# A change to a kernel

A Trainium2 kernel in Tile. Each change is traced through the code before it is run; then its result is given, and at the end why.

## The inputs

From the reference program:

~~~python
D_MODEL = 2048
BATCH = 1
SEQ = 256
DEPTH = 1
MLA_HEADS = 8
MLA_Q_RANK = 512
MLA_KV_RANK = 256
MLA_NOPE_DIM = 128
MLA_ROPE_DIM = 64
MLA_QK_DIM = MLA_NOPE_DIM + MLA_ROPE_DIM
MLA_V_DIM = 128
MLA_WIDTH = MLA_HEADS * MLA_V_DIM
ROPE_THETA = 10000.0
Q_BLOCK = 128
NEG_INF = -1e30
GLA_HEADS = 4
GLA_VALUE_DIM = D_MODEL // 2
GLA_KEY_DIM = GLA_VALUE_DIM // 2
GLA_HEAD_K = GLA_KEY_DIM // GLA_HEADS
GLA_HEAD_V = GLA_VALUE_DIM // GLA_HEADS
GLA_GATE_RANK = 16
GLA_GATE_TAU = 16.0
GLA_CHUNK = 64
MIX_WIDTH = MLA_WIDTH + GLA_VALUE_DIM
IN_SPLITS = (MLA_Q_RANK, MLA_KV_RANK, MLA_ROPE_DIM,
             GLA_KEY_DIM, GLA_KEY_DIM, GLA_VALUE_DIM, GLA_GATE_RANK, GLA_VALUE_DIM)
IN_COLS = sum(IN_SPLITS)
D_FF = -(-8 * D_MODEL // (3 * 256)) * 256
N_MOD = 6
RMS_EPS = 1e-6
N_META = 16
HEAD_DIM = 128
FOX_HEADS = 6
FOX_W = FOX_HEADS * HEAD_DIM
DIFF_HEADS = 4
DIFF_QK = 64
DIFF_V = 128
DIFF_W = DIFF_HEADS * DIFF_V
CONV_CH = 768
CONV_WIDTH = 31
D_FF_2 = 5632
O_FQ = 0
def setup_inputs(seed=0):
    out = dict(first_inputs(seed))
    for name, value in second_inputs(seed + 1).items():
        if name != "x":
            out[name + "_2"] = value
    return out
def setup_inputs(seed=0):
    import zlib
    import numpy as np
    out = dict(_drawn_inputs(seed))
    spreads = {}
    factors = {'g_pre_mix': 2.675,
     'g_post_mix': 3.994,
     'g_q': 8.0,
     'g_kv': 5.933,
     'g_gla': 13.775,
     'g_pre_ffn': 4.081,
     'g_post_ffn': 16.978,
     'b_f_2': 48.255,
     'lam_q1_2': 200.0,
     'lam_k1_2': 4.9,
     'lam_q2_2': 33.472,
     'lam_k2_2': 20.035,
     'g_sub_2': 53.874,
     'b_dw_2': 22.354,
     'ln_b_2': 119.866,
     'ln_g_2': 44.708,
     'g_pre_mix_2': 3.128,
     'g_post_mix_2': 12.417,
     'g_pre_ffn_2': 3.314,
     'g_post_ffn_2': 14.428}
    for name, (base, spread) in spreads.items():
        noise = np.random.default_rng([zlib.crc32(name.encode()), seed]).standard_normal(out[name].shape)
        drawn = base * np.exp(spread * noise) if base else spread * noise
        out[name] = __import__('jax').numpy.asarray(drawn.astype(out[name].dtype))
    for name, factor in factors.items():
        out[name] = (out[name] * factor).astype(out[name].dtype)
    return out
~~~

## The kernel

This version passes the check below. Parts that the changes do not touch are left out, as marked.

~~~python
import math
from collections import deque
from contextlib import ExitStack, contextmanager
import numpy as np
import concourse.bacc as bacc
import concourse.bass as bass
import concourse.tile as tile
from concourse import mybir
from concourse.bass_utils import run_bass_kernel_spmd
F32 = mybir.dt.float32
F32R = mybir.dt.float32r
BF16 = mybir.dt.bfloat16
# ... lines 13 to 18 left out
T = 256
D = 2048
KT = 16
NM = 16
L = T + NM
HQ = L - 14
FF = 44
# ... lines 26 to 47 left out
):
    COLS[_name] = (_n, _w)
# ... lines 50 to 60 stand in the diff
        for s in reversed(range(len(stages))):
# ... lines 62 to 67 stand in the diff
        self.q = deque()
    def add(self, gen):
        self.q.append(gen)
    def pump(self, n=1):
        while n and self.q:
            try:
                next(self.q[0])
                n -= 1
            except StopIteration:
                self.q.popleft()
    def drain(self):
# ... lines 79 to 85 stand in the diff
        self.ctx = ctx
# ... lines 87 to 95 left out
        self.used, self.raws, self.cur = {}, {}, None
# ... lines 97 to 104 stand in the diff
        self.n += 1
        return f"{s}_{self.n}"
    @contextmanager
    def phase(self, h2=0, h1=0, f=False, raw=0, own=None):
# ... lines 109 to 125 left out
        if raw:
            del self.raw_pools[own or "rawx"]
    def h2(self, shape, dt=F32, s="h2"):
        return self.p2.tile(shape, dt, tag="h2", name=self.nm(s))
    def hid(self, i):
        if self.yp and i < 10:
            return self.yp.tile([128, 2, L], F32R, tag="y", name=self.nm("hid"))
        return self.h2([128, 2, T], F32R, s="hid")
    def hh(self, shape, dt=F32R, s="hh"):
        return self.hp.tile(shape, dt, tag="hh", name=self.nm(s))
    def h1(self, shape, dt=F32, s="h1"):
        return self.p1.tile(shape, dt, tag="h1", name=self.nm(s))
# ... lines 138 to 141 left out
    def own(self, shape, dt=F32, s="own"):
        return self.const(shape, dt, s, self.pc)
    def ps(self, s="ps"):
        return self.pp.tile([128, 512], F32, tag="ps", name=self.nm(s))
    def col(self, name, i=0, n=1):
        o, w = COLS[name]
        return self.cols[:, o + i:o + i + n]
    def add_w(self, ap, pieces, pool="raw"):
        self.items.append(("w", ap, pieces, pool))
# ... lines 151 to 154 left out
    def issue_dma(self):
        while self.next_dma < min(len(self.items), self.dma_limit):
# ... lines 157 to 166 left out
            raw = pool.tile([128, 2048], F32, tag="raw", name=self.nm("raw"))
            self.nc.sync.dma_start(raw[:, :n], ap)
            self.raws[j] = raw
    def split_next(self):
        nc = self.nc
        while self.cur is None:
# ... lines 173 to 180 stand in the diff
            if kind == "ada":
                self.gemv(raw, *info)
# ... lines 183 to 189 stand in the diff
        n = left.pop(0)
        hi = self.wp.tile([128, 1024], F32R, tag="whi", name=self.nm("whi"))
        lo = self.wp.tile([128, 1024], F32R, tag="wlo", name=self.nm("wlo"))
# ... lines 193 to 195 left out
        if not left:
            self.cur = None
# ... lines 198 to 245 stand in the diff
            self.pending_ada = None
    def gemv_first(self):
        while self.items[self.next_item][0] == "ada":
            _, _, info, key = self.items[self.next_item]
# ... lines 250 to 272 left out
        self.nc.vector.tensor_tensor(out=a, in0=a, in1=self.col("b_ada", c, n), op=ALU.add)
    def mm3(self, ps, whi, wlo, xhi, xlo, start, stop, share=False):
        mm = self.nc.tensor.matmul
        mm(ps, whi, xhi, start=start, stop=False, skip_group_check=share)
        mm(ps, whi, xlo, start=False, stop=False, skip_group_check=share)
        mm(ps, wlo, xhi, start=False, stop=stop, skip_group_check=share)
    def split_hi_lo(self, dst, src, W, eng=None):
        self.nc.scalar.copy(dst[:, 0, :W], src)
        self.nc.vector.tensor_tensor(out=dst[:, 1, :W], in0=src, in1=dst[:, 0, :W].bitcast(F32), op=ALU.subtract)
    def rstd_from(self, ps, W, n, eps, out=None):
        nc = self.nc
        r = self.h1([128, W], s="rstd") if out is None else out
        nc.scalar.activation(r, ps, AF.Sqrt, scale=1.0 / n, bias=self.eps[eps])
        nc.vector.reciprocal(r, r)
        return r
    def plan(self):
        I = self.I
# ... lines 290 to 314 left out
        lo = len(self.items)
        for it in rest:
# ... lines 317 to 325 left out
        late = len(self.items) - 14
        self.spread(late, len(self.items) - 1, both[36:])
        self.spread(lo, late, both[:36])
# ... lines 329 to 338 stand in the diff
    def put_g2(self, it):
        c, i, j = it
        self.add_w(self.I["w_g2"][j], (1024, 1024))
# ... lines 342 to 346 left out
        for i, it in enumerate(self.items[lo:hi]):
# ... lines 348 to 353 left out
        nc, I = self.nc, self.I
# ... lines 355 to 359 left out
        self.ones = self.const([128, 128], s="ones")
# ... lines 361 to 368 left out
        self.ada = self.const([128, 96], s="ada")
# ... lines 370 to 375 left out
        nc, I = self.nc, self.I
# ... lines 377 to 380 left out
        self.ident, self.tri, self.swap, self.dup, self.swapdup = (
            k("ident"), k("tri"), k("swap"), k("dup"), k("swapdup"))
# ... lines 383 to 387 left out
        self.identb = self.const([128, 128], BF16, s="identb")
        self.maskb = self.const([128, 128], BF16, s="maskb")
# ... lines 390 to 438 left out
        x, W = self.x, T
        sides = Sides()
        with self.phase(own="mix1"):
# ... lines 442 to 458 left out
                st = self.ps("st")
# ... lines 460 to 502 left out
        hi, lo, n = self.take()
# ... lines 504 to 511 left out
        _, c, p = it
# ... lines 513 to 549 left out
    def make_h(self, xk, rstd, gcol, W, shift=None, heap=False):
# ... lines 551 to 561 left out
    def ntile(self, ps, hs, W):
        k = 0
        nk = len(hs)
        while k < nk:
            hi, lo, n = self.take()
            for j in range(n // 128):
                c = slice(j * 128, j * 128 + 128)
                self.mm3(ps, hi[:, c], lo[:, c], hs[k][:, 0, :W], hs[k][:, 1, :W], start=(k == 0), stop=(k == nk - 1))
# ... lines 570 to 590 stand in the diff
        W = T
        tiles = []
# ... lines 593 to 596 left out
        raw = [tiles[i // 2][:, (i % 2) * 256:(i % 2) * 256 + 256] for i in range(6)]
        self.cq, self.ckv = [], []
        res = []
        for lo, hi, nfeat in ((0, 4, 512), (4, 6, 256)):
            st = self.ps("cst")
# ... lines 602 to 607 left out
        for lo, hi, nfeat, st in res:
# ... lines 609 to 673 left out
                def fin(t=t, t1=t1):
                    p = self.ps("sw")
                    nc.tensor.matmul(p[:, :T], self.swap, t, start=True, stop=True)
                    nc.vector.tensor_tensor(out=t, in0=p[:, :T], in1=self.sin, op=ALU.mult)
                    nc.vector.tensor_tensor(out=t1, in0=t1, in1=t, op=ALU.add)
                    self.qr[j] = t1
# ... lines 680 to 700 left out
        ts = []
# ... lines 702 to 721 left out
        S = {}
# ... lines 723 to 737 left out
        def st1(h):
            d = S[h]
            eb, enb, ek = d["eb"], d["enb"], d["ek"]
            nc.vector.scalar_tensor_tensor(out=eb, in0=self.qg[h], scalar=dks, in1=eb, op0=ALU.mult, op1=ALU.mult)
            nc.vector.tensor_tensor(out=enb, in0=self.kg[h], in1=enb, op=ALU.mult)
            nc.vector.tensor_tensor(out=ek[:, 0:192], in0=self.kg[h][:, 0:192], in1=ek[:, 0:192], op=ALU.mult)
            d["qd"] = eb
# ... lines 745 to 802 left out
        S = {}
# ... lines 804 to 823 left out
        sc = 192 ** -0.5
        mm = nc.tensor.matmul
        S = {}
        def st0(h):
            ps = self.ps("sc")
            r = slice((h % 2) * 64, (h % 2) * 64 + 64)
            qt, kt = self.qn.pop(h), self.kn.pop(h)
            qn, kn, qr, kr = qt[:, h % 2, :T], kt[:, h % 2, :T], self.qr[h // 2], self.krot
            mm(ps[:, 0:128], qn[:, 0:128], kn[:, 0:128], start=True, stop=False)
            mm(ps[:, 0:128], qr[r, 0:128], kr[r, 0:128], start=False, stop=False)
            mm(ps[:, 0:128], self.identb, self.maskb, start=False, stop=True)
            mm(ps[:, 128:384], qn[:, 128:256], kn, start=True, stop=False)
            mm(ps[:, 128:384], qr[r, 128:256], kr[r, :], start=False, stop=False)
            mm(ps[:, 256:384], self.identb, self.maskb, start=False, stop=True)
            S[h] = dict(ps=ps)
        def st1(h):
            ps = S[h].pop("ps")
            S[h]["p"] = self.softmax(ps, ((0, 128), (128, 384)), sc)
        def st2(h):
            p = S[h].pop("p")
            pt = self.ps("pt")
            for i in range(3):
                nc.tensor.transpose(pt[:, i * 128:i * 128 + 128], p[:, i * 128:i * 128 + 128], self.ident)
            t = self.h2([128, 384], s="pT")
            nc.scalar.copy(t, pt[:, 0:384])
            S[h]["pT"] = t
        def st3(h):
            pT = S.pop(h)["pT"]
            ps = self.ps("pv")
            c = slice((h % 4) * 128, (h % 4) * 128 + 128)
            mm(ps[:, 0:256], self.vm[0][h // 4][:, c], pT[:, 0:256], start=True, stop=False)
            mm(ps[:, 128:256], self.vm[1][h // 4][:, c], pT[:, 256:384], start=False, stop=True)
            t = self.hh([128, 2, L], F32R, s="o")
            self.split_hi_lo(t, ps[:, :T], T)
            self.o[h] = t
        stages = [st0, st1, st2, st3]
# ... lines 860 to 866 left out
    def softmax(self, ps, segs, scale):
# ... lines 868 to 880 left out
        for i, (a, b) in enumerate(segs):
# ... lines 882 to 912 stand in the diff
            self.evac_f(ps, n, W, True, True)
    def evac_f(self, ps, n, W, first, last):
# ... lines 915 to 918 left out
        src = ps[:, :W] if first else f
# ... lines 920 to 930 left out
        nc.scalar.activation(f, src, AF.Copy, scale=self.gain(n))
    def post_norm(self, W):
        st = self.ps("st")
# ... lines 934 to 941 left out
    def residual(self, W, off, stats, gain, shift=None):
# ... lines 943 to 946 left out
        st = self.ps("st2")
        sqs = []
# ... lines 949 to 978 left out
        I = self.I
# ... lines 980 to 986 left out
    def ffn_core(self, conv, gain, lead):
# ... lines 988 to 992 left out
        for pi, (j0, nj) in enumerate(PARTS):
# ... lines 994 to 1001 left out
            def evac(j, pg, pu):
# ... lines 1003 to 1024 left out
                    v.scalar_tensor_tensor(out=s, in0=u, scalar=b[:, 1:2], in1=s, op0=ALU.add, op1=ALU.mult)
# ... lines 1026 to 1032 stand in the diff
                    self.f = self.fp.tile([128, KT, HQ], F32, name=self.nm("f"), tag="f")
# ... lines 1034 to 1041 left out
            for n in range(KT):
                ps = self.ps("d")
                self.ntile(ps[:, :T], hid, T)
                self.evac_f(ps, n, T, pi == 0, pi == len(PARTS) - 1)
    def ytile(self):
        if self.h is None:
            return self.hh([128, 2, L], s="y")
        self.ny = getattr(self, "ny", 0) + 1
        return self.yp.tile([128, 2, L], F32R, tag="y", name=self.nm("y"))
    def dump(self, name, ap):
# ... lines 1052 to 1069 stand in the diff
            nc.tensor.transpose(rt[0:n, i * 128:i * 128 + 128], self.r[:, a:a + n], self.ident)
        self.rt = self.own([128, 3], s="rt")
# ... lines 1072 to 1078 stand in the diff
                ps = [self.ps("p2") for _ in range(2)]
                self.ntile2(ps, self.h, [L] * 2, [0] * 2, pump)
# ... lines 1081 to 1089 stand in the diff
        v = nc.vector
        lamv = self.h1([128, 256], s="lamv")
        nc.scalar.dma_start(lamv, self.I["lam"].partition_broadcast(128))
# ... lines 1093 to 1104 left out
    def evac2(self, what, ps):
        nc = self.nc
        kind, i = what
# ... lines 1108 to 1127 left out
        elif kind in ("fq", "dq"):
            t = self.h1([128, HQ], s="q")
            v.scalar_tensor_tensor(out=t, in0=ps[:, 14:L], scalar=128 ** -0.5 if kind == "fq" else 1.0,
                                   in1=r[:, 14:L], op0=ALU.mult, op1=ALU.mult)
            self.u[kind, i] = t
        elif kind in ("fk", "dk"):
            t = self.h1([128, L], s="k")
            v.tensor_tensor(out=t, in0=ps[:, :L], in1=r, op=ALU.mult)
            self.u[kind, i] = t
# ... lines 1137 to 1143 stand in the diff
        nc.tensor.transpose(p[:, 0:128], t[:, 16:144], self.ident)
        nc.tensor.transpose(p[:, 128:256], t[:, 144:272], self.ident)
        nc.tensor.transpose(p[0:16, 256:384], t[:, 0:16], self.ident)
# ... lines 1147 to 1149 left out
        nc.scalar.activation(vf[:, 128:256], p[:, 128:256], AF.Copy, scale=self.rt[:, 1:2])
# ... lines 1151 to 1161 stand in the diff
        v = nc.vector
        P = slice(0, 6)
        e = self.h1([128, L], s="fe")
# ... lines 1165 to 1177 left out
        self.cum = self.own([128, L], s="cum")
        self.ncum = self.own([128, L], s="ncum")
# ... lines 1180 to 1214 stand in the diff
            nc.vector.scalar_tensor_tensor(out=ys[i], in0=ys[i], scalar=self.col("ln_g_2", i), in1=rstd,
# ... lines 1216 to 1219 left out
        for i in range(6):
            t = self.ytile()
            self.split_hi_lo(t, ys[i], HQ)
# ... lines 1223 to 1255 stand in the diff
        tr = nc.tensor.transpose
        tr(pt[:, 0:128], p[:, 16:144], self.ident)
        tr(pt[:, 128:256], p[:, 160:288], self.ident)
# ... lines 1259 to 1266 left out
    def fox_pv(self, h, v, pT, pm):
        nc = self.nc
        mm = nc.tensor.matmul
        ps = self.ps("fo")
        mm(ps[:, 2:258], v[:, 0], pT[:, 0:256], start=True, stop=False)
        mm(ps[:, 2:258], v[0:16, 2], pm[0:16, :], start=False, stop=False)
        mm(ps[:, 130:258], v[:, 1], pT[:, 256:384], start=False, stop=True)
        t = self.ytile()
        nc.scalar.copy(t[:, 0, 2:HQ], ps[:, 2:HQ])
        nc.vector.tensor_tensor(out=t[:, 1, 2:HQ], in0=ps[:, 2:HQ], in1=t[:, 0, 2:HQ].bitcast(F32),
                                op=ALU.subtract)
        self.y[h] = t
    def small_softmax(self, ps, n, scale):
        nc = self.nc
        v = nc.vector
        s3 = ps[0:2, 0:n * 16].rearrange("p (a b) -> p a b", b=16)
        mx = self.sm([128, 8], s="hmx")
        v.tensor_reduce(out=mx[0:2, 0:n], in_=s3, axis=AX.X, op=ALU.max)
        p = self.h1([128, n, 16], s="hp")
        v.tensor_tensor(out=p[0:2], in0=s3, in1=mx[0:2, 0:n].unsqueeze(2).to_broadcast([2, n, 16]),
                        op=ALU.subtract)
        nc.scalar.activation(p[0:2], p[0:2], AF.Exp, scale=scale)
        l = self.sm([128, 8], s="hl")
        v.tensor_reduce(out=l[0:2, 0:n], in_=p[0:2], axis=AX.X, op=ALU.add)
        v.reciprocal(l[0:2, 0:n], l[0:2, 0:n])
        return p, l
    def fox_halo(self):
        nc = self.nc
        mm = nc.tensor.matmul
        p, l = self.small_softmax(self.fhs, 6, 1.0)
        nc.vector.tensor_tensor(out=p[0:2], in0=p[0:2], in1=l[0:2, 0:6].unsqueeze(2).to_broadcast([2, 6, 16]),
                                op=ALU.mult)
        yield
        pt = self.ps("fht")
        for h in range(6):
            nc.tensor.transpose(pt[0:16, 2 * h:2 * h + 2], p[0:2, h, :], self.ident[0:2, 0:2])
        pT = self.sm([128, 12], s="hpT")
        nc.vector.tensor_copy(pT[0:16, :], pt[0:16, 0:12])
        yield
        po = self.ps("fho")
        for h in range(6):
            mm(po[:, 2 * h:2 * h + 2], self.u["fv", h][0:16, 2], pT[0:16, 2 * h:2 * h + 2], start=True, stop=True)
        for h in range(6):
            t = self.y[h]
            nc.scalar.copy(t[:, 0, 0:2], po[:, 2 * h:2 * h + 2])
            nc.vector.tensor_tensor(out=t[:, 1, 0:2], in0=po[:, 2 * h:2 * h + 2], in1=t[:, 0, 0:2].bitcast(F32),
                                    op=ALU.subtract)
        yield
    def diff(self):
        nc = self.nc
        v = nc.vector
        mm = nc.tensor.matmul
        sc = 64 ** -0.5
        S = {}
        yb = [self.h2([128, 4, 128], s="yd") for _ in range(2)]
        yh = self.h2([128, 4, 128], s="ydh")
        def st0(h):
            q, k = self.u["dq", h], self.u["dk", h]
            pss = []
            for m in range(2):
                r = slice(m * 64, m * 64 + 64)
                ps = self.ps("dsc")
                for b, (a, n) in enumerate(((0, 144), (144, 272))):
                    mm(ps[:, a:a + n], q[r, 2 + 128 * b:130 + 128 * b], k[r, 0:n], start=True, stop=False)
                    mm(ps[:, a + n - 128:a + n], self.identb, self.maskb, start=False, stop=True)
                pss.append(ps)
            S[h] = pss
# ... lines 1334 to 1359 left out
        def st2(h):
            S[h] = self.p_transpose(S[h])
        def st3(h):
            pT, pm = S.pop(h)
            vn = self.u["dv", h]
            ps = self.ps("do")
            for b in range(2):
                o = ps[:, b * 128:b * 128 + 128]
                mm(o, pm[0:16, b * 128:b * 128 + 128], vn[0:16, 2], start=True, stop=False)
                mm(o, pT[:, b * 128:b * 128 + 128], vn[:, 0], start=False, stop=(b == 0))
                if b:
# ... lines 1371 to 1377 stand in the diff
            r = slice(m * 64, m * 64 + 64)
            for h in range(4):
                o = ps[0:2, h * 16:h * 16 + 16]
                mm(o, self.u["dq", h][r, 0:2], self.u["dk", h][r, 0:16], start=True, stop=False)
                mm(o, self.identb[0:16, 14:16], self.maskb[0:16, 0:16], start=False, stop=True)
            pm_.append(ps)
        yield
        (p1, l1), (p2, l2) = [self.small_softmax(ps, 4, sc) for ps in pm_]
        v.tensor_scalar(out=l2[0:2, 0:4], in0=l2[0:2, 0:4], scalar1=self.lam[0:2], scalar2=None, op0=ALU.mult)
        for p, l in ((p1, l1), (p2, l2)):
            v.tensor_tensor(out=p[0:2], in0=p[0:2], in1=l[0:2, 0:4].unsqueeze(2).to_broadcast([2, 4, 16]),
                            op=ALU.mult)
        v.tensor_tensor(out=p1[0:2], in0=p1[0:2], in1=p2[0:2], op=ALU.subtract)
        yield
        pt = self.ps("dht")
        for h in range(4):
            nc.tensor.transpose(pt[0:16, 2 * h:2 * h + 2], p1[0:2, h, :], self.ident[0:2, 0:2])
        pT = self.sm([128, 8], s="hpT")
        v.tensor_copy(pT[0:16, :], pt[0:16, 0:8])
        yield
        po = self.ps("dho")
# ... lines 1399 to 1439 left out
    def run(self):
# ... lines 1441 to 1445 left out
        at = lambda t, o=0: (lambda k: t[:, o + k:o + k + 1])
        with self.tc.tile_pool(name="csilu", bufs=1) as cs:
            self.csilu = cs.tile([128, D], F32, name="csilu", tag="csilu")
            self.c32 = cs.tile([128, 16, 32], F32, name="c32", tag="c32")
            self.arows = cs.tile([128, 512], F32, name="arows", tag="arows")
# ... lines 1451 to 1453 left out
            with self.phase(f=True):
# ... lines 1455 to 1458 left out
                with self.phase(h2=16, h1=12):
# ... lines 1460 to 1463 left out
                    self.ffn_core(False, at(mod2), self.residual(T, NM, (T, NM), at(gf), shift))
                with self.phase(h1=12):
                    self.dump("x1", self.x)
                    self.dump("ada", self.ada)
# ... lines 1468 to 1477 stand in the diff
                    self.out_proj_b(self.y, HQ, g("g_post_mix_2"))
                    self.y = None
                with self.phase(h2=6, h1=14):
                    self.ffn_core(True, g("g_post_ffn_2"), self.residual(HQ, 14, (HQ, 14), g("g_pre_ffn_2")))
                    self.dump("h2a", self.x)
                    self.final()
def tiles_of(w, k_order=None):
    K, N = w.shape
    t = w.reshape(K // 128, 128, N // 128, 128).transpose(2, 1, 0, 3)
# ... lines 1487 to 1510 stand in the diff
def layouts(i):
    f = np.float32
# ... lines 1513 to 1530 left out
    for j in range(4):
        rope = np.concatenate([uq[:, 2 * j, 128:], uq[:, 2 * j + 1, 128:]], 1)
# ... lines 1533 to 1539 stand in the diff
    ts = []
    for k, n in TILES2:
        if k == "ff":
            c = w[:, 2304:2310]
            c = np.concatenate([c] * 21 + [c[:, :2]], 1)
# ... lines 1545 to 1554 stand in the diff
        o, n = COLS[name]
        cols[:, o:o + n] = v.reshape(128, n)
    for n in ("b_ada", "g_pre_mix", "g_post_mix", "g_pre_ffn", "g_post_ffn", "g_q", "g_kv", "g_pre_mix_2",
# ... lines 1558 to 1580 left out
    I = {}
    for name, v in arrays.items():
        I[name] = nc.dram_tensor(f"in_{name}", list(v.shape), mybir.dt.from_np(v.dtype), kind="ExternalInput").ap()
# ... lines 1584 to 1597 left out
~~~

## The check

Each version is built for the chip and then run in the instruction-level simulator with its race detector on. The run must end, and the outputs must be finite and agree with the reference within bounds. A version can fail by a data race, a semaphore race, a deadlock, NaN or inf, wrong values, a read of memory that it has not written, or a refusal by the build. The simulator fills memory that was never written with NaN and refuses most reads of bytes that still belong to an earlier tile. Tile gives a tile its slot at its first write; tiles of one tag take their slots in the order in which the code first writes them, while other ready work may be reordered; a deadlock over slots is found when the kernel is built.

## Change 1, to the kernel above

~~~diff
--- before.py
+++ after.py
@@ -50,11 +50,14 @@
     _n += _w
 NCOLS = _n
 KC = {n: i * 128 for i, n in enumerate(("ident", "tri", "swap", "dup", "swapdup", "mask"))}
-TILES2 = ([("ff", 0)] + [(k, i) for i in range(6) for k in ("ca", "cg")]
-          + [(k, i) for i in range(4) for k in ("dq", "dk", "dv")]
-          + [(k, i) for i in range(6) for k in ("fq", "fk", "fv")])
-ORDER1 = list(range(8, 16)) + list(range(8))
-ORDER2 = list(range(10, 16)) + list(range(6, 10)) + list(range(6))
+TILES2 = ([("ff", 0)] + [(k, i) for i in range(6) for k in ("ca", "cg")] + [("dv", i) for i in range(4)]
+          + [(k, i) for i in range(4) for k in ("dq", "dk")] + [("fv", i) for i in range(6)]
+          + [(k, i) for i in range(6) for k in ("fq", "fk")])
+FIRST, FIRST2 = 3, 5
+EARLY1 = list(range(8, 16))
+LATE1 = list(range(8))
+EARLY2 = list(range(10, 16)) + list(range(6, 10)) + [0, 1, 2]
+LATE2 = [3, 4, 5]
 def pipe(items, stages, every=1):
     n = len(items)
     for t in range((n - 1) * every + len(stages)):
@@ -62,6 +65,22 @@
             i, rest = divmod(t - s, every)
             if rest == 0 and 0 <= i < n:
                 stages[s](items[i])
+        yield
+def stream(n, ready, stages):
+    m = len(stages)
+    at = []
+    i = 0
+    while i < n or at:
+        for s in reversed(range(m)):
+            for it in [x for x in at if x[1] == s]:
+                stages[s](it[0])
+                it[1] += 1
+        at = [x for x in at if x[1] < m]
+        if i < n and ready(i):
+            stages[0](i)
+            if m > 1:
+                at.append([i, 1])
+            i += 1
         yield
 class Sides:
     def __init__(self):
@@ -79,7 +98,7 @@
         while self.q:
             self.pump(1)
 class Kernel:
-    RAW, PIECES = 4, 4
+    RAW, PIECES = 4, 3
     def __init__(self, nc, tc, ctx, I, out, dbg=None):
         self.nc, self.tc, self.I, self.out, self.dbg = nc, tc, I, out, dbg
         pool = lambda name, bufs, **kw: ctx.enter_context(tc.tile_pool(name=name, bufs=bufs, **kw))
@@ -97,8 +116,8 @@
         self.ready = deque()
         self.deferred = []
         self.yp = None
+        self.left, self.piece = 0, None
         self.dma_limit = 1 << 30
-        self.n_ready = 0
         self.pending_ada, self.take_no, self.ada_due = None, 0, 0
         self.rx = self.const([128, L], s="rx")
     def nm(self, s):
@@ -173,8 +192,6 @@
             if self.next_item == len(self.items):
                 return False
             j = self.next_item
-            if j not in self.raws:
-                return False
             self.next_item += 1
             kind, ap, info, key = self.items[j]
             raw = self.raws.pop(j)
@@ -183,7 +200,9 @@
                 self.used[key] -= 1
                 self.issue_dma()
             elif kind == "rows":
-                self.ready.append((raw, info, key))
+                self.rows(raw, *info)
+                self.used[key] -= 1
+                self.issue_dma()
             else:
                 self.cur = [raw, list(info), 0, key]
         raw, left, o, key = self.cur
@@ -198,48 +217,38 @@
             self.used[key] -= 1
             self.issue_dma()
         self.ready.append((hi, lo, n))
-        self.n_ready += 1
         return True
     def fill(self):
-        while self.n_ready < self.PIECES - 1 and self.split_next():
+        while len(self.ready) < self.PIECES - 1 and self.split_next():
             pass
     def take(self):
-        self.rows()
-        while not self.n_ready:
-            self.split_next()
-            self.rows()
         p = self.ready.popleft()
-        self.n_ready -= 1
         self.fill()
         self.take_no += 1
         if self.pending_ada and self.take_no >= self.ada_due:
             self.finish_ada()
         return p
-    def rows(self):
+    def rows(self, raw, v, j):
         mm = self.nc.tensor.matmul
-        while self.ready and isinstance(self.ready[0][1], tuple):
-            raw, (v, j), key = self.ready.popleft()
-            last = j == (15 if v > 0 else 3)
-            if j == 0:
-                self.pa = self.ps("pa")
-            for g in range(4):
-                mm(self.pa[32 * g:32 * g + 32, :], self.c32[:, j if v > 0 else 4 * j + g, :],
-                   raw[:, 512 * g:512 * g + 512], start=(j == 0), stop=last, skip_group_check=True)
-            self.used[key] -= 1
-            self.issue_dma()
-            if last:
-                self.nc.scalar.copy(self.arows, self.pa)
-                def fin(v=v):
-                    ps = self.ps("pa2")
-                    n, c = (4, v * 16) if v > 0 else (1, -4 * v)
-                    for i in range(4):
-                        mm(ps[:, i:4 * n:4], self.arows[:, i * 128:i * 128 + 128],
-                           self.ident[:, 0:128:32] if v > 0 else self.ones[:, 0:1],
-                           start=(i == 0), stop=True, skip_group_check=True)
-                    self.nc.vector.tensor_tensor(out=self.ada[:, c:c + 4 * n], in0=ps[:, 0:4 * n],
-                                                 in1=self.col("b_ada", c, 4 * n), op=ALU.add)
-                self.pending_ada = fin
-                self.ada_due = self.take_no + 2
+        last = j == (15 if v > 0 else 3)
+        if j == 0:
+            self.pa = self.ps("pa")
+        for g in range(4):
+            mm(self.pa[32 * g:32 * g + 32, :], self.c32[:, j if v > 0 else 4 * j + g, :],
+               raw[:, 512 * g:512 * g + 512], start=(j == 0), stop=last, skip_group_check=True)
+        if last:
+            self.nc.scalar.copy(self.arows, self.pa)
+            def fin(v=v):
+                ps = self.ps("pa2")
+                n, c = (4, v * 16) if v > 0 else (1, -4 * v)
+                for i in range(4):
+                    mm(ps[:, i:4 * n:4], self.arows[:, i * 128:i * 128 + 128],
+                       self.ident[:, 0:128:32] if v > 0 else self.ones[:, 0:1],
+                       start=(i == 0), stop=True, skip_group_check=True)
+                self.nc.vector.tensor_tensor(out=self.ada[:, c:c + 4 * n], in0=ps[:, 0:4 * n],
+                                             in1=self.col("b_ada", c, 4 * n), op=ALU.add)
+            self.pending_ada = fin
+            self.ada_due = self.take_no + 2
     def finish_ada(self):
         if self.pending_ada:
             self.pending_ada()
@@ -329,10 +338,8 @@
         n = len(self.items)
         self.ffn_items("")
         self.spread(n + 2, n + 28, [self.ada_item(5, j) for j in range(16)])
-        for i in range(21):
-            for c in range(2):
-                self.add_w(I["w_in2"][i, c], (1024, 1024))
-        self.add_w(I["w_in2_last"], (1024, 1024))
+        for i in range(43):
+            self.add_w(I["w_in2"][i], (1024, 1024))
         for n in range(KT):
             self.add_w(I["w_out2"][n], (1024, 1024))
         self.ffn_items("2")
@@ -570,21 +577,26 @@
                 k += 1
     def ntile2(self, outs, hs, W, offs, pump=None, lead=None):
         m = len(outs)
+        left = 0
         if lead:
             next(lead)
             next(lead)
             hs = self.h
-        for k in range(0, KT, 8 // m):
-            hi, lo, _ = self.take()
-            for i in range(8 // m):
-                for t, (ps, w, off) in enumerate(zip(outs, W, offs)):
-                    c = slice((i * m + t) * 128, (i * m + t) * 128 + 128)
-                    h = hs[k + i]
-                    self.mm3(ps[:, :w], hi[:, c], lo[:, c], h[:, 0, off:off + w], h[:, 1, off:off + w],
-                             start=(k + i == 0), stop=(k + i == KT - 1))
-            if pump:
-                pump()
-            if lead:
+        for k in range(KT):
+            h = hs[k]
+            for t, (ps, w, off) in enumerate(zip(outs, W, offs)):
+                if not left:
+                    hi, lo, n = self.take()
+                    left = n // 128
+                    c0 = 0
+                c = slice(c0, c0 + 128)
+                self.mm3(ps[:, :w], hi[:, c], lo[:, c], h[:, 0, off:off + w], h[:, 1, off:off + w],
+                         start=(k == 0), stop=(k == KT - 1))
+                left -= 1
+                c0 += 128
+                if pump and not left:
+                    pump()
+            if lead and k % 2:
                 next(lead, None)
     def mla_pre(self):
         nc = self.nc
@@ -882,31 +894,36 @@
             nc.vector.tensor_scalar(out=p[:, a:b], in0=p[:, a:b], scalar1=l[:, i:i + 1], scalar2=None, op0=ALU.mult)
         return p
     def out_proj_a(self, sides, src, W):
-        order = ORDER1 if W == T else ORDER2
         self.pss = [self.ps("o") for _ in range(4)]
-        self.half(src, order[:8], W, True, sides)
+        self.part(src, EARLY1 if W == T else EARLY2, W, True, sides)
         for s in sides:
             s.drain()
-    def half(self, src, ks, W, first, sides=()):
+    def part(self, src, ks, W, first, sides=()):
+        i = 0
         for n in range(4):
-            hi, lo, _ = self.take()
-            for i, k in enumerate(ks):
-                s = slice(i * 128, i * 128 + 128)
+            for k in ks:
+                if self.left == 0:
+                    self.piece = self.take()
+                    self.left = 8
+                s = slice((8 - self.left) * 128, (9 - self.left) * 128)
+                hi, lo, _ = self.piece
                 x = src[k]
                 self.mm3(self.pss[n][:, :W], hi[:, s], lo[:, s], x[:, 0, :W], x[:, 1, :W],
-                         start=(first and i == 0), stop=(not first and i == 7))
-                if i % 2:
+                         start=(first and k == ks[0]), stop=(not first and k == ks[-1]))
+                self.left -= 1
+                i += 1
+                if i % 4 == 0:
                     self.flush()
                     for sd in sides:
                         sd.pump(1)
             if not first:
                 self.evac_f(self.pss[n], n, W, True, True)
     def out_proj_b(self, src, W, gain):
-        order = ORDER1 if W == T else ORDER2
+        early, late = (EARLY1, LATE1) if W == T else (EARLY2, LATE2)
         self.f = self.fp.tile([128, KT, HQ], F32, name=self.nm("f"), tag="f")
         self.gain = gain
-        self.half(src, order[8:], W, False)
-        hs = [src[i] for i in order]
+        self.part(src, late, W, False)
+        hs = [src[i] for i in early + late]
         for n in range(4, KT):
             ps = self.ps("o")
             self.ntile(ps[:, :W], hs, W)
@@ -1026,7 +1043,7 @@
                 pend.append(s)
             j = j0
             while j < j0 + nj:
-                m = 2 if j == 0 else 1
+                m = FIRST if j == 0 else 1
                 pss = [self.ps("gu") for _ in range(2 * m)]
                 self.ntile2(pss, self.h, [WG, WU] * m, [0, d if conv else 0] * m, lead=lead if j == 0 else None)
                 if j == 0:
@@ -1052,18 +1069,15 @@
         if self.dbg is not None and name in self.dbg:
             self.nc.sync.dma_start(self.dbg[name], ap)
     def in_proj2_first(self, lead):
-        self.first = [self.ps("p2") for _ in range(4)]
-        self.ntile2(self.first, self.h, [L] * 4, [0] * 4, lead=lead)
+        self.first = [self.ps("p2") for _ in range(FIRST2)]
+        self.ntile2(self.first, self.h, [L] * FIRST2, [0] * FIRST2, lead=lead)
     def in_proj2(self):
-        self.sa, self.sb = Sides(), Sides()
+        self.sa, self.sb, self.sc = Sides(), Sides(), Sides()
         self.y = [None] * 16
         self.u = {}
-        tick = [0]
         def pump():
-            tick[0] += 1
-            if tick[0] % 2:
-                self.sa.pump(1)
-            self.sb.pump(1)
+            for sd in (self.sc, self.sb, self.sa):
+                sd.pump(1)
         rt = self.ps("rt")
         for i, (a, n) in enumerate(((16, 128), (144, 128), (0, 16))):
             nc = self.nc
@@ -1072,7 +1086,7 @@
         nc.vector.tensor_copy(self.rt[:, 0:2], rt[:, 0:256:128])
         nc.vector.tensor_copy(self.rt[0:16, 2:3], rt[0:16, 256:257])
         i = 0
-        while i < 42:
+        while i < len(TILES2):
             if i == 0:
                 ps, self.first = self.first, None
             else:
@@ -1081,9 +1095,6 @@
             for t, p in enumerate(ps):
                 self.evac2(TILES2[i + t], p)
             i += len(ps)
-        ps = self.ps("p2")
-        self.ntile(ps[:, :L], self.h, L)
-        self.evac2(TILES2[42], ps)
         self.h = None
     def lambda_(self):
         nc = self.nc
@@ -1137,7 +1148,7 @@
         else:
             t = self.h1([128, L], s="vT")
             nc.scalar.copy(t, ps[:, :L])
-            self.sb.add(self.vnat(kind, i, t))
+            (self.sb if kind == "dv" else self.sc).add(self.vnat(kind, i, t))
     def vnat(self, kind, i, t):
         nc = self.nc
         p = self.ps("vt")
@@ -1151,11 +1162,9 @@
         nc.scalar.activation(vf[0:16, 256:384], p[0:16, 256:384], AF.Copy, scale=self.rt[0:16, 2:3])
         self.u[kind, i] = v
         yield
-        if kind == "fv":
-            self.sb.add(self.fox(i))
-            if i == 5:
-                self.sb.add(self.fox_halo())
-        elif i == 3:
+        if kind == "fv" and i == 5:
+            self.sc.add(self.fox())
+        if kind == "dv" and i == 3:
             self.sb.add(self.diff())
     def forget(self, t):
         nc = self.nc
@@ -1180,35 +1189,44 @@
         v.tensor_copy(self.cum[P], a[P])
         v.tensor_scalar(out=self.ncum[P], in0=a[P], scalar1=-1.0, scalar2=None, op0=ALU.mult)
     def conv(self, i, u):
-        nc = self.nc
-        y = self.tmpc[i] if hasattr(self, "tmpc") else None
+        v = self.nc.vector
         if i == 0:
-            self.tmpc = [self.h1([128, HQ], s="cv") for _ in range(6)]
-            y = self.tmpc[0]
+            self.tmpc = []
+        y = [self.h1([128, HQ], s="cv") for _ in range(2)]
+        self.tmpc.append(y[0])
         w = lambda k: self.col("w_dw_2", i * 31 + k)
-        nc.vector.tensor_scalar(out=y, in0=u[:, 0:HQ], scalar1=w(0), scalar2=None, op0=ALU.mult)
-        for k in range(1, 31):
-            nc.vector.scalar_tensor_tensor(out=y, in0=u[:, k:k + HQ], scalar=w(k), in1=y, op0=ALU.mult, op1=ALU.add)
-            if k % 6 == 0:
+        for k in range(31):
+            x, t = u[:, k:k + HQ], y[k % 2]
+            if k < 2:
+                v.tensor_scalar(out=t, in0=x, scalar1=w(k), scalar2=None, op0=ALU.mult)
+            else:
+                v.scalar_tensor_tensor(out=t, in0=x, scalar=w(k), in1=t, op0=ALU.mult, op1=ALU.add)
+            if k % 3 == 2:
                 yield
-        nc.vector.tensor_scalar(out=y, in0=y, scalar1=self.col("b_dw_2", i), scalar2=None, op0=ALU.add)
+        v.scalar_tensor_tensor(out=y[0], in0=y[0], scalar=self.col("b_dw_2", i), in1=y[1], op0=ALU.add, op1=ALU.add)
     def conv_norm(self):
         nc = self.nc
         ys = self.tmpc
+        yield
+        yield
         st = self.ps("mu")
         for i in range(6):
             nc.tensor.matmul(st[:, :HQ], self.ones, ys[i], start=(i == 0), stop=(i == 5))
         mu = self.h1([128, HQ], s="mu")
         nc.scalar.activation(mu, st[:, :HQ], AF.Copy, scale=1.0 / 768)
         yield
-        st = self.ps("var")
+        sqs = []
         for i in range(6):
             nc.vector.tensor_tensor(out=ys[i], in0=ys[i], in1=mu, op=ALU.subtract)
             sq = self.h1([128, HQ], s="sq")
             nc.scalar.activation(sq, ys[i], AF.Square)
-            nc.tensor.matmul(st[:, :HQ], self.ones, sq, start=(i == 0), stop=(i == 5))
+            sqs.append(sq)
             if i % 2:
                 yield
+        st = self.ps("var")
+        for i in range(6):
+            nc.tensor.matmul(st[:, :HQ], self.ones, sqs[i], start=(i == 0), stop=(i == 5))
+        yield
         rstd = self.rstd_from(st[:, :HQ], HQ, 768, 1e-6)
         yield
         for i in range(6):
@@ -1223,33 +1241,37 @@
             self.y[10 + i] = t
             if i % 2:
                 yield
-    def fox(self, h):
+    def fox(self):
         nc = self.nc
         mm = nc.tensor.matmul
-        q, k, v = self.u["fq", h], self.u["fk", h], self.u["fv", h]
-        e = self.ident[0:6, h:h + 1]
-        ps = self.ps("fs")
-        for b, (a, n) in enumerate(((0, 144), (144, 272))):
-            qs = slice(2 + 128 * b, 130 + 128 * b)
-            o = ps[:, a:a + n]
-            mm(o, q[:, qs], k[:, 0:n], start=True, stop=False)
-            mm(o, self.cum[0:6, 16 + 128 * b:144 + 128 * b], e.to_broadcast([6, n]), start=False, stop=False)
-            mm(o, e.to_broadcast([6, 128]), self.ncum[0:6, 0:n], start=False, stop=False)
-            mm(ps[:, a + n - 128:a + n], self.identb, self.maskb, start=False, stop=True)
-        if h == 0:
-            self.fhs = self.ps("fhs")
-        o = self.fhs[0:2, h * 16:h * 16 + 16]
-        mm(o, q[:, 0:2], k[:, 0:16], start=True, stop=False)
-        mm(o, self.cum[0:6, 14:16], e.to_broadcast([6, 16]), start=False, stop=False)
-        mm(o, e.to_broadcast([6, 2]), self.ncum[0:6, 0:16], start=False, stop=False)
-        mm(o, self.identb[0:16, 14:16], self.maskb[0:16, 0:16], start=False, stop=True)
-        yield
-        p = self.softmax(ps, ((0, 144), (144, 416)), 1.0)
-        yield
-        pT, pm = self.p_transpose(p)
-        yield
-        self.fox_pv(h, v, pT, pm)
-        yield
+        S = {}
+        self.fhs = self.ps("fhs")
+        def st0(h):
+            q, k = self.u["fq", h], self.u["fk", h]
+            e = self.ident[0:6, h:h + 1]
+            ps = self.ps("fs")
+            for b, (a, n) in enumerate(((0, 144), (144, 272))):
+                qs = slice(2 + 128 * b, 130 + 128 * b)
+                o = ps[:, a:a + n]
+                mm(o, q[:, qs], k[:, 0:n], start=True, stop=False)
+                mm(o, self.cum[0:6, 16 + 128 * b:144 + 128 * b], e.to_broadcast([6, n]), start=False, stop=False)
+                mm(o, e.to_broadcast([6, 128]), self.ncum[0:6, 0:n], start=False, stop=False)
+                mm(ps[:, a + n - 128:a + n], self.identb, self.maskb, start=False, stop=True)
+            o = self.fhs[0:2, h * 16:h * 16 + 16]
+            mm(o, q[:, 0:2], k[:, 0:16], start=True, stop=False)
+            mm(o, self.cum[0:6, 14:16], e.to_broadcast([6, 16]), start=False, stop=False)
+            mm(o, e.to_broadcast([6, 2]), self.ncum[0:6, 0:16], start=False, stop=False)
+            mm(o, self.identb[0:16, 14:16], self.maskb[0:16, 0:16], start=False, stop=True)
+            S[h] = ps
+            del self.u["fq", h], self.u["fk", h]
+        def st1(h):
+            S[h] = self.softmax(S[h], ((0, 144), (144, 416)), 1.0)
+        def st2(h):
+            S[h] = self.p_transpose(S[h])
+        def st3(h):
+            self.fox_pv(h, self.u["fv", h], *S.pop(h))
+        yield from stream(6, lambda h: ("fk", h) in self.u, [st0, st1, st2, st3])
+        yield from self.fox_halo()
     def p_transpose(self, p):
         nc = self.nc
         pt, pm = self.ps("pt"), self.ps("pm")
@@ -1371,7 +1393,7 @@
                     mm(o, pT[:, 256:384], vn[:, 1], start=False, stop=True)
             for b in range(2):
                 (nc.scalar.copy if b else v.tensor_copy)(yb[b][:, h], ps[:, b * 128:b * 128 + 128])
-        yield from pipe(range(4), [st0, st1, st2, st3])
+        yield from stream(4, lambda h: ("dk", h) in self.u, [st0, st1, st2, st3])
         pm_ = []
         for m in range(2):
             ps = self.ps("dhs")
@@ -1468,10 +1490,10 @@
                     self.in_proj2_first(self.residual(T, NM, (L, 0), lambda k: self.col("g_pre_mix_2", k)))
                     self.dump("x2", self.x)
         with self.tc.tile_pool(name="y", bufs=10) as self.yp:
-            with self.phase(h2=12, h1=24, own="mix2"):
+            with self.phase(h2=16, h1=26, own="mix2"):
                 self.lambda_()
                 self.in_proj2()
-                self.out_proj_a([self.sa, self.sb], self.y, HQ)
+                self.out_proj_a([self.sc, self.sb, self.sa], self.y, HQ)
             g = lambda n: (lambda k: self.col(n, k))
             with self.phase(f=True):
                 with self.phase(h1=14):
@@ -1487,24 +1509,21 @@
     return t if k_order is None else t[:, :, k_order]
 def cols_of(v):
     return v.reshape(-1, 128).T
-def out_layout(w, order):
-    t = tiles_of(w, order)
-    r = t.reshape(16, 128, 16 * 128).copy()
-    half = t[0:4].reshape(4, 128, 2, 8, 128)
-    for h in range(2):
-        for c in range(2):
-            r[2 * h + c] = half[2 * c:2 * c + 2, :, h].transpose(1, 0, 2, 3).reshape(128, 2048)
-    return r
+def out_layout(w, early, late):
+    t = tiles_of(w)
+    b = [t[n, :, k] for ks in (early, late) for n in range(4) for k in ks]
+    b += [t[n, :, k] for n in range(4, 16) for k in early + late]
+    return blocks(b)
+def blocks(b):
+    return np.stack(b, 1).reshape(128, len(b) // 16, 2048).transpose(1, 0, 2)
 def pair_layout(ts):
-    m = len(ts)
-    t = np.stack(ts, 2)
-    return t.reshape(128, m, 2048).transpose(1, 0, 2)
+    return blocks([t[:, k] for k in range(16) for t in ts])
 def ffn_layout(p, gate, up, down):
     g, u = tiles_of(gate), tiles_of(up)
     d = tiles_of(down)
-    gu = [pair_layout([g[0], u[0], g[1], u[1]]).reshape(2, 2, 128, 2048)]
-    gu += [pair_layout([g[j], u[j]])[None] for j in range(2, FF)]
-    out = {f"gu{p}": np.concatenate(gu)}
+    gu = [pair_layout([t[j] for j in range(FIRST) for t in (g, u)])]
+    gu += [pair_layout([g[j], u[j]]) for j in range(FIRST, FF)]
+    out = {f"gu{p}": np.concatenate(gu).reshape(FF, 2, 128, 2048)}
     for i, (j0, nj) in enumerate(PARTS):
         out[f"down{p}_{i}"] = d[:, :, j0:j0 + nj].reshape(16, 128, nj * 128)
     return out
@@ -1533,7 +1552,7 @@
         t = tiles_of(np.concatenate([uq[:, 2 * j, :128], uq[:, 2 * j + 1, :128], rope], 1))
         uqs.append(t.transpose(1, 0, 2, 3).reshape(128, 1536))
     a["w_uq"] = np.stack(uqs)
-    a["w_out"] = out_layout(i["w_out"][0], ORDER1)
+    a["w_out"] = out_layout(i["w_out"][0], EARLY1, LATE1)
     a.update(ffn_layout("", i["w_ffn_gate"][0], i["w_ffn_up"][0], i["w_ffn_down"][0]))
     w = i["w_in_2"][0]
     base = dict(fq=0, fk=768, fv=1536, dq=2310, dk=2822, dv=3334, ca=3846, cg=4614)
@@ -1545,10 +1564,8 @@
         else:
             c = w[:, base[k] + 128 * n:base[k] + 128 * n + 128]
         ts.append(tiles_of(c)[0])
-    w2 = [pair_layout(ts[0:4]).reshape(2, 2, 128, 2048)]
-    a["w_in2"] = np.concatenate(w2 + [pair_layout(ts[n:n + 2])[None] for n in range(4, 42, 2)])
-    a["w_in2_last"] = ts[42].reshape(128, 2048)
-    a["w_out2"] = out_layout(i["w_out_2"][0], ORDER2)
+    a["w_in2"] = np.concatenate([pair_layout(ts[:FIRST2])] + [pair_layout(ts[n:n + 2]) for n in range(FIRST2, 43, 2)])
+    a["w_out2"] = out_layout(i["w_out_2"][0], EARLY2, LATE2)
     a.update(ffn_layout("2", i["w_gate_2"][0], i["w_up_2"][0], i["w_down_2"][0]))
     cols = np.zeros((128, NCOLS), f)
     def put(name, v):
~~~

### Trace

1. The diff, in order.
 - `TILES2` reordered: dv before dq/dk, fv before fq/fk. `FIRST`=3, `FIRST2`=5. `EARLY2` has 13 entries and includes fox heads 0, 1, 2; `LATE2` is 3, 4, 5.
 - New `stream` generator. `PIECES` 4→3 (tags whi/wlo). `self.left`, `self.piece` added.
 - `rows` runs inside `split_next` (tag ps, raw slots); `take` pops without a loop.
 - `w_in2` becomes 43 raws; `ntile2` cuts pieces by block; `part` replaces `half`.
 - FFN's first group holds 6 banks; the first in-projection holds 5.
 - Three sides `sc`, `sb`, `sa`, each pumped once per piece.
 - `conv` uses two partial sums (tag h1); `conv_norm` is staged; `fox` is one streamed generator with `fox_halo` at its end; `diff` uses `stream`.
 - mix2 becomes h2=16, h1=26. Host layouts follow.

2. Weights. `blocks` puts 16 blocks of 128 columns in each raw. `w_in2`: 5·16=80 blocks make 5 raws, and 19 pairs of 32 blocks make 38; together 43, as `range(43)` asks. FFN: 3·2·16=96 blocks make 6 raws, 41 pairs make 82, total 88 = 44·2. `w_out2`: early is 4·13=52 blocks, six pieces and four blocks, so `self.left` is 4 when `out_proj_a` ends. Late takes 12: four from the kept `self.piece`, then eight from a new one, leaving 0. Layout and consumption agree.

3. Could `raws.pop(j)` miss, now that the guard is gone? When `self.cur` is None, each earlier item has done `used[key] -= 1` and `issue_dma()`, `rows` items included, since they no longer wait in `ready`. The issue limits and the initial fill are in left-out lines. On the printed lines the miss that the guard covered was a rows raw held in the queue, and that case is removed.

4. PE and PSUM. st2 is open together with FFN's six gu banks: seven. Five p2 plus rt make six. PSUM has eight banks per partition, so no bank shortage shows. `rows` writes its own tile, and no other group shares it.

5. Conv. `y[0]` gets k=0 and `y[1]` gets k=1 by `tensor_scalar` before either is read as `in1`. k=30 lands in `y[0]`; the last op adds bias and `y[1]`. The sum is complete. Yields come at k=2, 5, ..., 29: ten per convolution.

6. Which y tiles take slots of `yp` (bufs=10)? `ytile` uses `yp` while `self.h` is not None, and `self.h = None` comes only after the whole loop of `in_proj2`. The loop runs 19 pairs with 32/8=4 pumps each: 76 pumps per side.

7. Fox. fv5 is index 30, closed by the 13th pair (29, 30). Six pairs remain: (fq0, fk0) to (fq5, fk5), 24 pumps. The `sc` queue holds only vnats before `fox`. After fk0's evacuation, the next pair's four pumps give st0, st1, st2, st3 of head 0, and `fox_pv` calls `self.ytile()`. Head 4's fk is index 40, so its st3 falls at about the fourth pump of the last pair. A few yields of lag could cost a head, but about four or five fox tiles are asked of `yp` before `self.h` is None. Earlier, fox heads queued on `sb` behind diff and the fv vnats.

8. Diff. dk3 is index 24, closed by the 10th pair. Nine pairs remain, 36 pumps. The streamed part needs four more, the halo part has four printed yields, and the tail is left out. It can hardly outlast 36 pumps, so y[6..9] add four yp tiles. `part` reads y[6] at i=6, after one pump, so they must be about finished anyway.

9. Conv outputs. `part` begins with k=10, 11, 12, 13 before its first pump (at `i % 4 == 0`, i=4). A None there would stop the trace at `x[:, 0, :W]`. `sa` needs 60 yields for the convolutions, and the printed parts of `conv_norm` add about 8 before its left-out lines, so the outputs fall near the end of the 76. For the trace to go on, y[10..13] must have been made by `ytile` while `self.h` was set: at least four yp tiles, probably six.

10. Sum: conv at least 4, diff 4, fox 4 to 5: 12 to 15 tiles of tag "y" for 10 slots. Can one be released before the rest are written? Once complete, each y is read only by `part` and by `hs = [src[i] for i in early + late]`, used up to n=15 in `out_proj_b`. A slot returns only after that last reader. Those `ntile` matmuls also need all the y tiles, the eleventh and later included. The eleventh's first write waits for a release, and every release waits for matmuls behind that write: a cycle. Widening h1 and h2 does not touch this tag. The passing order kept fox behind diff on one side, so fewer fox tiles were asked of `yp` before `self.h` is None.

11. Second place: halo columns. `fox_pv` writes `t[:, 0, 2:HQ]`; columns 0:2 come from `fox_halo`, after all heads. fk5 is evacuated after the last pump of `in_proj2`, so in `part` the pumps at i=4 and i=8 give st0(5) and st1(5). k=0 is the eleventh block of n=0 and reads `x[:, 0, :W]` with W=HQ, columns 0:2 included. The halo write needs about the seventh pump, near i=28. Tile orders accesses as written, so that matmul reads two columns never written. Before, the early half held no fox head. No printed line closes this.

12. Ranking. The slot cycle on tag "y" is met at build, before any simulation; the unwritten halo columns would be met in the simulator if the build went through. The left-out tails of diff and conv_norm blur the slot count, yet the order in which `part` reads pins most of it. The forecast is a deadlock over the y slots, with the unwritten read as the next candidate.

Verdict before the run: it deadlocks (chance of passing: 5 in 100).

### Result

The version deadlocked.

~~~text
DeadlockException: Deadlock detected!
Tile raw_2363_16473 (needed by I-16474, InstDMACopy from kernel.py::187) is waiting for a slot of tag 'raw' of pool 'raw' (bufs=4); all of that tag's slots are held by raw_2303_16095, raw_2319_16191, raw_2334_16283, raw_2347_16382.
Tile y_2360_16466 (needed by I-16467, InstTensorCopy from kernel.py::289) is waiting for a slot of tag 'y' of pool 'y' (bufs=10); all of that tag's slots are held by y_2246_15719, y_2251_15759, y_2260_15816, y_2268_15866, y_2279_15948, y_2305_16125, y_2336_16313, y_2351_16418, y_2352_16421, y_2359_16463.
If the tiles on a line above must be live at the same time, raise bufs= for their tag or give some of them another tag.
  line 1611, in kernel: build(nc, arrays)
  line 1606, in build: with tile.TileContext(nc) as tc, ExitStack() as ctx, tc.manual_schedule():
~~~

## Trying a fix

Steps 10 and 11 found both faults: y_2360 is the eleventh tile of tag 'y' for bufs=10. Its printed neighbours match conv_norm's pairs; the raw line likely follows. Moving conv's splits after `self.h = None` leaves nine; draining before `part` completes the halos.

~~~diff
--- before.py
+++ after.py
@@ -1097,4 +1097,6 @@
             i += len(ps)
         self.h = None
+        for sd in (self.sb, self.sc, self.sa):
+            sd.drain()
     def lambda_(self):
         nc = self.nc
@@ -1236,4 +1238,6 @@
             nc.scalar.activation(ys[i], ys[i], AF.Silu, bias=self.col("ln_b_2", i))
         yield
+        while self.h is not None:
+            yield
         for i in range(6):
             t = self.ytile()
~~~

Four diff tiles and five fox heads ask `yp` for nine of ten slots. Six conv tiles and head 5 use `hh`, seven slots, likely free once the last in-projection has read h. The six `ys` stay longer in h1, which needed more during the squares. Draining makes every early y, halos included, complete before `part` reads it. Left-out pool sizes and the second FFN, not yet reached, are the main risks. Chance of passing: 77 in 100.

The patched version passed the check.

The run confirms that the check passes with the conv splits held back and the sides drained; nothing was run on a chip. The patch cures the slot cycle. Step 11's halo read never showed in a run, and neither hunk was tested alone. In mix2, `out_proj_a` now gets empty sides, so no side work is pumped between its pieces. That `hh` had room, and that diff asks `yp` for four tiles, rested on left-out lines.

## Why change 1 failed

Tiles that their common readers free only together need as many slots as there are tiles. `ytile` sets the pool by `self.h`, so the count that matters is of the calls made before `self.h = None`. In the earlier kernel each fox head queued on `sb` behind diff, which kept fox's calls late; the exact count there rests partly on left-out lines.

The halo rule is separate: every column that `part` reads must be written earlier in the code. In the earlier kernel the early half held no fox head, and `drain` ran before the late half.

On a chip. The build stops while the instructions are being ordered, so no program exists and nothing reaches a chip.

The trace in hindsight. Step 10 decided it, and the deadlock came where steps 10 and 12 put it, at build. Step 8 is false in a number: it says "the halo part has four printed yields", but three are printed, after `pm_.append(ps)`, after the subtraction and after the copy to `pT`. Steps 8 and 9 rested partly on unprinted tails of diff and conv_norm.

The message names no "ps" tag and the error is not raised in `raws.pop(j)`, which fits steps 3 and 4.

Step 11's second fault recounts correctly: k=0 is the eleventh block, and the halo write comes at the seventh pump. No run reached it. The patched version lacks it, since `sd.drain()` finishes `fox_halo` before `out_proj_a` starts.

To carry over. When a change moves producers earlier or pumps them faster, count how many tiles of each tag are requested before the condition that redirects them, here `self.h is None`, and compare that with `bufs` if their common reader frees none until all exist.
